# A change to a kernel

A Trainium2 kernel in raw Bass for eight cores. Each change is traced through the code before it is run; then its result is given, and at the end why.

## The inputs

From the reference program:

~~~python
D_MODEL = 1024
BATCH = 1
SEQ = 1024
DEPTH = 1
MIX_WIDTH = D_MODEL
ATTN_WIDTH = MIX_WIDTH // 2
POOL_WIDTH = MIX_WIDTH - ATTN_WIDTH
N_DIFF_HEADS = 4
DIFF_HEAD_DIM = ATTN_WIDTH // N_DIFF_HEADS // 2
DIFF_V_DIM = 2 * DIFF_HEAD_DIM
POOL_WINDOWS = (2, 4, 8, 16)
N_POOL_GROUPS = len(POOL_WINDOWS)
POOL_GROUP_DIM = POOL_WIDTH // N_POOL_GROUPS
IN_WIDTH = 3 * ATTN_WIDTH + POOL_WIDTH
FF_MULTIPLE = 256
D_FF = ((8 * D_MODEL + 3 * FF_MULTIPLE - 1) // (3 * FF_MULTIPLE)) * FF_MULTIPLE
Q_BLOCK = 128
NORM_EPS = 1e-5
kernel_name = "hymba_diffattn_multiscale_pool_block"
_drawn_inputs = setup_inputs
def setup_inputs(seed: int = 0) -> dict:
    key = jax.random.key(seed)
    ks = jax.random.split(key, 14)
    f32 = jnp.float32
    def nrm(k, shape, fan_in):
        return jax.random.normal(k, shape, f32) * (fan_in ** -0.5)
    def gain(k, shape):
        return 1.0 + 0.02 * jax.random.normal(k, shape, f32)
    return {
        "x": jax.random.normal(ks[0], (BATCH, SEQ, D_MODEL), f32),
        "norm1_g": gain(ks[1], (DEPTH, D_MODEL)),
        "w_in": nrm(ks[2], (DEPTH, D_MODEL, IN_WIDTH), D_MODEL),
        "lam_qk": 0.1 * jax.random.normal(ks[3], (DEPTH, 4, DIFF_HEAD_DIM), f32),
        "subln_g": gain(ks[4], (DEPTH, DIFF_V_DIM)),
        "pool_w": nrm(ks[5], (DEPTH, N_POOL_GROUPS, POOL_GROUP_DIM, POOL_GROUP_DIM), POOL_GROUP_DIM),
        "pool_scale": gain(ks[6], (DEPTH, POOL_WIDTH)),
        "w_out": nrm(ks[7], (DEPTH, MIX_WIDTH, D_MODEL), MIX_WIDTH),
        "norm2_g": gain(ks[8], (DEPTH, D_MODEL)),
        "w_gate": nrm(ks[9], (DEPTH, D_MODEL, D_FF), D_MODEL),
        "w_up": nrm(ks[10], (DEPTH, D_MODEL, D_FF), D_MODEL),
        "w_down": nrm(ks[11], (DEPTH, D_FF, D_MODEL), D_FF),
        "final_g": gain(ks[12], (D_MODEL,)),
    }
def setup_inputs(seed=0):
    import zlib
    import numpy as np
    out = dict(_drawn_inputs(seed))
    spreads = {}
    factors = {'lam_qk': 8.0, 'subln_g': 5.884, 'pool_scale': 5.288, 'norm2_g': 5.004, 'final_g': 2.894}
    for name, (base, spread) in spreads.items():
        noise = np.random.default_rng([zlib.crc32(name.encode()), seed]).standard_normal(out[name].shape)
        drawn = base * np.exp(spread * noise) if base else spread * noise
        out[name] = __import__('jax').numpy.asarray(drawn.astype(out[name].dtype))
    for name, factor in factors.items():
        out[name] = (out[name] * factor).astype(out[name].dtype)
    return out
~~~

## The kernel

This version passes the check below. Parts that the changes do not touch are left out, as marked.

~~~python
import math
from contextlib import ExitStack
import numpy as np
import concourse.bass as bass
from concourse import mybir
F32 = mybir.dt.float32
F32R = mybir.dt.float32r
ALU = mybir.AluOpType
ACT = mybir.ActivationFunctionType
CORES = 8
P = 128
BANK = 512
KIB = 1024
SEQ = D = 1024
HD = 64
H = G = 4
FF = 2816
NT = SEQ // P
KD = D // P
HALF = SEQ // 2
ATTN = H * P
POOL_WINDOWS = (2, 4, 8, 16)
NORM_EPS = 1e-5
LAMBDA_INIT = 0.8 - 0.6 * math.exp(-0.3 * 0)
SCALE = HD ** -0.5
MASKED = -1.0e30
LOWEST = -3.0e38
DMA_SCRATCH = 1024
RUNS = 4
RUN = P // RUNS
STRETCH = SEQ // RUNS
HALO = max(POOL_WINDOWS)
SEEN = HALO + RUN
OWN = RUNS * SEEN
OTILE = OWN // 2
SPLIT = 6
FC = 256
NCH = FF // FC
FB = FC // P
GU_SLOTS, DN_SLOTS, DN_HIGH = 5, 4, 3
def hybrid_block(nc, x_all, x_cols, x_own, x_res, w_q, w_k01, w_k23, w_v, w_u, w_out, w_gu, w_dn, g1_col, g2, gf, lam,
                 subln_col, pool_w, pscale_col, q_pos, k_pos, inv_count, out):
    with ExitStack() as ctx:
        def sem(name):
            return ctx.enter_context(nc.semaphore(name))
        def at(name, offset, shape, dt=F32):
            return nc.alloc_sbuf_tensor_at(name, [P, *shape], dt, offset=offset)
        RA = 2 * KIB
        RB = RA + 64 * KIB
        RC = RB + 64 * KIB
        RD = RC + 32 * KIB
        RE = RD + 28 * KIB
        RF = RE + 16 * KIB
# ... lines 54 to 80 left out
        sq_junk = [at("sq_junk0", RD, [D]), at("sq_junk1", RD + 4 * KIB, [D])]
        kpos = at("kpos", RD + 8 * KIB, [SEQ])
        xo_junk_v = at("xo_junk_v", RD + 12 * KIB, [D])
        xo = at("xo", RD + 16 * KIB, [2, D])
        xo_junk = at("xo_junk", RD + 24 * KIB, [D])
        attT_hi = at("attT_hi", RD, [SPLIT, H, P], F32R)
        attT_late = at("attT_late", RD + 12 * KIB, [NT - SPLIT, H, P])
        attT_lo = at("attT_lo", RD + 16 * KIB, [SPLIT, H, P], F32R)
        x2 = at("x2", RD + 24 * KIB, [D])
        k_at = [RD, RD + 4 * KIB, RC + 16 * KIB, RC + 20 * KIB]
        kT = [at(f"kT{h}", o, [SEQ]) for h, o in enumerate(k_at)]
        wq = at("wq", RE, [H, KD, P])
        wu = [at(f"wu{g}", RE + g * 4 * KIB, [KD, P]) for g in range(G)]
        wv = at("wv", RE, [KD, ATTN])
        h2n = at("h2n", RE, [D])
        h2T_hi = at("h2T_hi", RE + 4 * KIB, [KD, P], F32R)
        h2T_lo = at("h2T_lo", RE + 8 * KIB, [KD, P], F32R)
        y_out = at("y_out", RE + 12 * KIB, [D])
        mask = at("mask", RF, [SEQ])
        g2_row = at("g2_row", RF, [D])
        gf_row = at("gf_row", RF, [D])
        rs_row = at("rs_row", RF + 4 * KIB, [SEQ])
        qT = at("qT", RF + 8 * KIB, [H, P])
        mix_hi = at("mix_hi", RF + 4 * KIB, [KD, P], F32R)
        mix_lo = at("mix_lo", RF + 8 * KIB, [KD, P], F32R)
        inv_cnt = at("inv_cnt", RF + 12 * KIB, [G, P])
        ident = at("ident", RF + 14 * KIB, [P])
        small = [RF + 14 * KIB + 512]
        def tiny(name, n):
            offset, small[0] = small[0], small[0] + 32 * -(-n // 8)
            return at(name, offset, [n])
        g1c, pscale, sub_gain = tiny("g1c", KD), tiny("pscale", G), tiny("sub_gain", 2)
# ... lines 113 to 134 left out
        PS = ctx.enter_context(nc.psum_tensor("PS", [P, 8, BANK], F32))
        def bank(b):
            return PS[:, b, :]
        K_BANK = {(0, 0): 0, (0, 1): 1, (1, 0): 2, (1, 1): 3, (2, 0): 4, (2, 1): 5, (3, 0): 4, (3, 1): 5}
        XO_BANK, Q_BANK, S_BANK, T_BANK = 4, 6, 0, 6
        RS_BANK, U_BANK = (7, 5), (4, 5)
        Y_BANK, AT_BANK, A_BANK, H2_BANK, GU_BANK, FT_BANK = 7, 6, 2, 6, 2, 4
        WARM_BANK = 7
        def k_done(h, half):
            return 2 * h + half + 1
        def rooted(t):
            return 1 if t < 4 else 2 if t < 6 else 3
        WO_PARTS = (slice(4, 6), slice(0, 2), slice(2, 4), slice(6, 8))
        LAST_PARTS = (slice(0, HALF), slice(HALF, HALF + 256), slice(HALF + 256, D))
        def out_cols(cols):
            return PS[:, cols.start // BANK, cols.start % BANK:(cols.stop - 1) % BANK + 1]
        def runs(ap):
            return ap.rearrange("p (r n) -> p r n", r=RUNS)
        def u_cols(g):
            return slice(HALO - POOL_WINDOWS[g], SEEN)
# ... lines 155 to 161 left out
        wv_here, x2_here, g2_here, gf_here = sem("wv_here"), sem("x2_here"), sem("g2_here"), sem("gf_here")
        wo_here = [sem(f"wo_here{i}") for i in range(4)]
        gu_here = [[sem(f"gu_here{s}_{i}") for i in range(2)] for s in range(GU_SLOTS)]
        dn_here = [sem(f"dn_here{s}") for s in range(DN_SLOTS)]
        ident_set, mhalf_set, poolc, dvec = sem("ident_set"), sem("mhalf_set"), sem("poolc"), sem("dvec")
        sq_o, sq_o_v, pow_o, xon_ready, xo_mm, hto_a, hto_v = (
            sem("sq_o"), sem("sq_o_v"), sem("pow_o"), sem("xon_ready"), sem("xo_mm"), sem("hto_a"), sem("hto_v"))
        sq_x, pow_x, rs_mm, rs_row_ready = sem("sq_x"), sem("pow_x"), sem("rs_mm"), sem("rs_row_ready")
        xt_hi, xt_lo, hn_hi, hn_lo, hn_late = sem("xt_hi"), sem("xt_lo"), sem("hn_hi"), sem("hn_lo"), sem("hn_late")
        q_mm, qt_ready, u_mm, u_ready = sem("q_mm"), sem("qt_ready"), sem("u_mm"), sem("u_ready")
        lam_ready, lam_a, mask_ready = sem("lam_ready"), sem("lam_a"), sem("mask_ready")
        wk_hi, wk_lo, k_mm, kt_ready = sem("wk_hi"), sem("wk_lo"), sem("k_mm"), sem("kt_ready")
        s_mm, s_read, nb_ready, exp_done, att_ready = (
            sem("s_mm"), sem("s_read"), sem("nb_ready"), sem("exp_done"), sem("att_ready"))
        res_ready, y_mm, y_hi, y_lo = sem("res_ready"), sem("y_mm"), sem("y_hi"), sem("y_lo")
        t_mm, t_hi, t_lo = sem("t_mm"), sem("t_hi"), sem("t_lo")
        z_mm, z_even, z_odd, a_mm = sem("z_mm"), sem("z_even"), sem("z_odd"), sem("a_mm")
        sq_a, sq_a_v, ms_a_ready, pow_a, an_ready, at_mm, at_hi, at_lo = (
            sem("sq_a"), sem("sq_a_v"), sem("ms_a_ready"), sem("pow_a"), sem("an_ready"), sem("at_mm"), sem("at_hi"), sem("at_lo"))
        wo_hi, wo_lo, o_mm = sem("wo_hi"), sem("wo_lo"), sem("o_mm")
        x2_ready, sq_2, pow_2, h2_ready = sem("x2_ready"), sem("sq_2"), sem("pow_2"), sem("h2_ready")
# ... lines 183 to 188 left out
        y_ready = [sem(f"y_ready{i}") for i in range(2)]
        def halves(i):
            return slice(i * HALF, (i + 1) * HALF)
        def block_cols(i):
            return slice(i * P, (i + 1) * P)
        def xt_part(n):
            return (0, halves(n)) if n < 2 else (n - 1, slice(0, SEQ))
# ... lines 196 to 198 left out
            def load_xt(n):
                k, cols = xt_part(n)
                sp.dma_start(xT_raw[:, k, cols], x_cols[k, :, cols]).then_inc(xt_here[n], 16)
            def load_wk01(i):
                ks = slice(2 * i, 2 * i + 2)
                sp.dma_start(wk01_raw[:, ks, :], w_k01[:, ks, :]).then_inc(wk_here[i], 16)
            def load_wk23(h):
                sp.dma_start(wk23_raw[h - 2][:, :, :], w_k23[h - 2]).then_inc(wk_here[2 + h], 16)
            def load_x(t):
                sp.dma_start(xn[:, t, :], x_all[t * P:(t + 1) * P, :]).then_inc(x_here[t], 16)
            def load_wq(h):
                sp.dma_start(wq[:, h, :, :], w_q[:, h, :, :]).then_inc(wq_here[h], 16)
# ... lines 211 to 244 left out
            def load_gu(c):
                if c >= GU_SLOTS:
                    sp.wait_ge(gu_mm, c - GU_SLOTS + 1)
                for i in range(2):
                    ks = slice(4 * i, 4 * i + 4)
                    sp.dma_start(gu_raw[c % GU_SLOTS][:, ks, :], w_gu[c, :, ks, :]).then_inc(gu_here[c % GU_SLOTS][i], 16)
            def load_dn(c):
                if c >= DN_SLOTS:
                    sp.wait_ge(d_mm, c - DN_SLOTS + 1)
                sp.dma_start(dn_raw[c % DN_SLOTS][:, :, :], w_dn[c]).then_inc(dn_here[c % DN_SLOTS], 16)
# ... lines 255 to 278 left out
        def _(gp):
            chain = [0]
            def link(ins):
                chain[0] += 1
                ins.then_inc(poolc, 1)
                gp.wait_ge(poolc, chain[0])
# ... lines 285 to 288 left out
            gp.wait_ge(mhalf_set, 1)
            def root(ss, ms, rs, n, done, rows=slice(0, P)):
                link(nc.gpsimd.tensor_scalar(ms, ss, 1.0 / n, NORM_EPS, ALU.mult, ALU.add))
                nc.gpsimd.tensor_tensor(rs, ms, mhalf[rows, 0:ms.shape[-1]], ALU.pow).then_inc(done, 1)
            rows = slice(0, OTILE)
            gp.wait_ge(sq_o, 1)
# ... lines 295 to 301 left out
            def root_parts(parts, ready, ss, ms, rs, done):
                gp.wait_ge(ready, 1)
                link(nc.gpsimd.tensor_scalar(ms[:, 0:1], ss[:, 0:1], NORM_EPS, None, ALU.add))
                for i in range(1, parts):
                    gp.wait_ge(ready, i + 1)
                    link(nc.gpsimd.tensor_tensor(ms[:, i:i + 1], ms[:, i - 1:i], ss[:, i:i + 1], ALU.add))
                nc.gpsimd.tensor_tensor(rs[:, 0:1], ms[:, parts - 1:parts], mhalf[:, 0:1], ALU.pow).then_inc(done, 1)
# ... lines 309 to 311 left out
        def _(act):
            nc.scalar.preload_act_table_set("natural_log_exp_and_others")
            def high_wk01(i):
                ks = slice(2 * i, 2 * i + 2)
                act.wait_ge(wk_here[i], 16)
                nc.scalar.copy(wk01_high[:, ks, :], wk01_raw[:, ks, :]).then_inc(wk_hi, 1)
            def high_wk23(h):
                act.wait_ge(wk_here[2 + h], 16)
                nc.scalar.copy(wk23_high[h - 2][:, :, :], wk23_raw[h - 2][:, :, :]).then_inc(wk_hi, 1)
            def high_xt(n):
                k, cols = xt_part(n)
                act.wait_ge(xt_here[n], 16)
                nc.scalar.activation(xT_hi[:, k, cols], xT_raw[:, k, cols], ACT.Copy, scale=g1c[:, k:k + 1]).then_inc(xt_hi, 1)
            def square_x(t):
                act.wait_ge(x_here[t], 16)
                if t >= 2:
                    act.wait_ge(sq_x, t - 1)
                nc.scalar.activation(sq_junk[t % 2][:, :], xn[:, t, :], ACT.Square, accum_out=ss_x[:, t:t + 1]).then_inc(sq_x, 1)
            def high_h(t):
                act.wait_ge(pow_x, rooted(t))
                nc.scalar.activation(xn_hi[:, t, :], xn[:, t, :], ACT.Copy, scale=rs_x[:, t:t + 1]).then_inc(hn_hi, 1)
            def copy_rs(i):
                act.wait_ge(rs_mm, i + 1)
                nc.scalar.copy(rs_row[:, halves(i)], bank(RS_BANK[i])).then_inc(rs_row_ready, 1)
            def copy_q(first, last):
                act.wait_ge(q_mm, last + 1)
                nc.scalar.copy(qT[:, first:last + 1, :], bank(Q_BANK)[:, first * P:(last + 1) * P].rearrange(
                    "p (h c) -> p h c", c=P)).then_inc(qt_ready, last + 1 - first)
            def exps(h):
                for r in range(2):
                    i = 2 * h + r
                    act.wait_ge(nb_ready, i + 1)
                    nc.scalar.activation(prob[:, h % 2, r, :], prob[:, h % 2, r, :], ACT.Exp, bias=nbias[:, i:i + 1],
                                         scale=SCALE, accum_out=lsum[:, i:i + 1]).then_inc(exp_done, 1)
            def high_t(h):
                if h == 0:
                    act.wait_ge(s_mm, 2)
                for b in range(2):
                    act.wait_ge(t_mm, 2 * h + b + 1)
                    blocks = bank(T_BANK + b).rearrange("p (n c) -> p n c", c=P)
                    n = min(SPLIT - 4 * b, 4)
                    nc.scalar.copy(attT_hi[:, 4 * b:4 * b + n, h, :], blocks[:, 0:n, :]).then_inc(t_hi, 1)
                    if n < 4:
                        nc.scalar.copy(attT_late[:, :, h, :], blocks[:, n:4, :]).then_inc(t_hi, 1)
            def copy_u(g):
                act.wait_ge(u_mm, g + 1)
                b, i = divmod(g, 2)
                seen = u_cols(g)
                nc.scalar.copy(runs(uT[b][:, i, :])[:, :, seen],
                               runs(bank(U_BANK[b])[:, i * OWN:(i + 1) * OWN])[:, :, seen]).then_inc(u_ready, 1)
            def high_y():
                act.wait_ge(y_mm, 1)
                act.wait_ge(pool_here, 32)
                for g in range(G):
                    nc.scalar.activation(mix_hi[:, H + g, :], bank(Y_BANK)[:, block_cols(g)], ACT.Copy,
                                         scale=pscale[:, g:g + 1]).then_inc(y_hi, 1)
# ... lines 368 to 385 left out
                    k = 2 * b + i
                    nc.scalar.activation(hTo[:, k, :], bank(XO_BANK + b)[:, i * OWN:(i + 1) * OWN], ACT.Copy,
                                         scale=g1c[:, k:k + 1]).then_inc(hto_a, 1)
            for t in range(4, NT):
                square_x(t)
            high_h(0)
            copy_rs(0)
            copy_rs(1)
            copy_q(0, 0)
            high_h(1)
            act.wait_ge(lam_ready, 1)
            nc.scalar.activation(lam_exp[:, :], lam_sum[:, :], ACT.Exp).then_inc(lam_a, 1)
            copy_q(1, 1)
            exps(0)
            high_wk23(3)
            high_h(2)
            exps(1)
            copy_q(2, 3)
            high_h(3)
            high_t(0)
            high_h(4)
            exps(2)
            high_h(5)
            high_t(1)
            copy_u(0)
            exps(3)
            copy_u(1)
            copy_u(2)
            high_t(2)
            copy_u(3)
            high_t(3)
            def high_wo(i):
                act.wait_ge(wo_here[i], 16)
                if i == 3:
                    act.wait_ge(y_mm, 1)
                nc.scalar.copy(wo_high[:, WO_PARTS[i], :], wo_raw[:, WO_PARTS[i], :]).then_inc(wo_hi, 1)
            def high_gu(c, i):
                ks = slice(4 * i, 4 * i + 4)
                act.wait_ge(gu_here[c % GU_SLOTS][i], 16 * (c // GU_SLOTS + 1))
                if c < 2:
                    act.wait_ge(z_mm, KD)
                else:
                    act.wait_ge(gu_mm, c - 1)
                nc.scalar.copy(gu_high[c % 2][:, ks, :], gu_raw[c % GU_SLOTS][:, ks, :]).then_inc(gu_hi, 1)
            nc.scalar.preload_act_table_set("silu_and_others")
            for d in range(0, KD, 2):
# ... lines 432 to 436 left out
            def high_dn(c):
                act.wait_ge(dn_here[c % DN_SLOTS], 16 * (c // DN_SLOTS + 1))
                if c == 0:
                    act.wait_ge(z_mm, KD)
                elif c < DN_HIGH:
                    act.wait_ge(o_mm, 2)
                else:
                    act.wait_ge(d_mm, c - DN_HIGH + 1)
                nc.scalar.copy(dn_high[c % DN_HIGH][:, :, :], dn_raw[c % DN_SLOTS][:, :, :]).then_inc(dn_hi, 1)
            high_gu(0, 0)
            act.wait_ge(a_mm, 1)
# ... lines 448 to 455 left out
            def high_h2(i):
                act.wait_ge(h2_mm, i + 1)
                nc.scalar.copy(h2T_hi[:, 4 * i:4 * i + 4, :],
                               bank(H2_BANK + i).rearrange("p (n c) -> p n c", c=P)).then_inc(h2_hi, 1)
            def square_x2(i):
                act.wait_ge(x2_ready, i + 1)
                nc.scalar.activation(y_out[:, halves(i)], x2[:, halves(i)], ACT.Square, scale=D ** -0.5,
                                     accum_out=ss_2[:, i:i + 1]).then_inc(sq_2, 1)
# ... lines 464 to 470 left out
            def silu(c):
                act.wait_ge(gu_mm, c + 1)
                if c >= 2:
                    act.wait_ge(gated_ready, c - 1)
                nc.scalar.activation(silu_g[:, c % 2, :], bank(GU_BANK + c % 2)[:, 0:FC], ACT.Silu,
                                     scale=rs_2[:, 0:1]).then_inc(silu_done, 1)
            def high_act(c):
                act.wait_ge(ft_mm, c + 1)
                if c >= 2:
                    act.wait_ge(d_mm, c - 1)
                nc.scalar.copy(act_hi[:, c % 2, :], bank(FT_BANK + c % 2)[:, 0:FC]).then_inc(act_hi_ready, 1)
# ... lines 482 to 496 left out
            act.wait_ge(y_gain, len(LAST_PARTS))
            nc.scalar.activation(y_out[:, halves(1)], y_out[:, halves(1)], ACT.Copy, scale=rs_3[:, 0:1]).then_inc(y_ready[1], 1)
        @block.vector
        def _(ve):
            chain = [0]
            def link(ins):
                chain[0] += 1
                ins.then_inc(dvec, 1)
                ve.wait_ge(dvec, chain[0])
            def low_wk01(i):
                ks = slice(2 * i, 2 * i + 2)
                ve.wait_ge(wk_hi, i + 1)
                nc.vector.tensor_tensor(wk01_low[:, ks, :], wk01_raw[:, ks, :], wk01_high[:, ks, :].bitcast(F32),
                                        ALU.subtract).then_inc(wk_lo, 1)
            def low_wk23(h):
                ve.wait_ge(wk_hi, 3 + h)
                nc.vector.tensor_tensor(wk23_low[h - 2][:, :, :], wk23_raw[h - 2][:, :, :],
                                        wk23_high[h - 2][:, :, :].bitcast(F32), ALU.subtract).then_inc(wk_lo, 1)
            def low_xt(n):
                k, cols = xt_part(n)
                ve.wait_ge(xt_hi, n + 1)
                nc.vector.scalar_tensor_tensor(out=xT_lo[:, k, cols], in0=xT_raw[:, k, cols], scalar=g1c[:, k:k + 1],
                                               in1=xT_hi[:, k, cols].bitcast(F32), op0=ALU.mult,
                                               op1=ALU.subtract).then_inc(xt_lo, 1)
            def low_h(t):
                ve.wait_ge(hn_hi, t + 1)
                nc.vector.scalar_tensor_tensor(out=xn_lo[:, t, :], in0=xn[:, t, :], scalar=rs_x[:, t:t + 1],
                                               in1=xn_hi[:, t, :].bitcast(F32), op0=ALU.mult,
                                               op1=ALU.subtract).then_inc(hn_lo, 1)
            def late_h(t):
                ve.wait_ge(pow_x, rooted(t))
                nc.vector.tensor_scalar(xn[:, t, :], xn[:, t, :], rs_x[:, t:t + 1], None, ALU.mult).then_inc(hn_late, 1)
            def scaled_kt(h, half):
                ve.wait_ge(k_mm, k_done(h, 1 if h == 2 else half))
                ve.wait_ge(rs_row_ready, half + 1)
                nc.vector.tensor_tensor(kT[h][:, halves(half)], bank(K_BANK[h, half]), rs_row[:, halves(half)],
                                        ALU.mult).then_inc(kt_ready, 1)
            def pooling(g):
                w = POOL_WINDOWS[g]
                u = runs(uT[g // 2][:, g % 2, :])
                first = HALO - w + 2
                ve.wait_ge(u_ready, g + 1)
                link(nc.vector.tensor_tensor(win[0][:, :, first:SEEN], u[:, :, first:SEEN], u[:, :, first - 1:SEEN - 1], ALU.add))
                a, reach = 0, 2
                while reach < w:
                    first += reach
                    link(nc.vector.tensor_tensor(win[1 - a][:, :, first:SEEN], win[a][:, :, first:SEEN],
                                                 win[a][:, :, first - reach:SEEN - reach], ALU.add))
                    a, reach = 1 - a, 2 * reach
                mean = win[1 - a][:, :, HALO:SEEN]
                link(nc.vector.tensor_tensor(mean, win[a][:, :, HALO:SEEN], runs(inv_cnt[:, g, :]), ALU.mult))
                nc.vector.tensor_tensor(runs(resid[:, g, :]), mean, u[:, :, HALO:SEEN], ALU.subtract).then_inc(res_ready, 1)
                ve.wait_ge(res_ready, g + 1)
            def mask_max(h):
                ve.wait_ge(s_mm, h + 1)
                if h >= 2:
                    ve.wait_ge(t_mm, 2 * (h - 1))
                for r in range(2):
                    i = 2 * h + r
                    nc.vector.tensor_tensor_reduce(
                        out=prob[:, h % 2, r, :],
                        in0=PS[:, S_BANK + 2 * r:S_BANK + 2 * r + 2, :].rearrange("p b n -> p (b n)"),
                        in1=mask[:, :], scale=1.0, scalar=LOWEST, op0=ALU.add, op1=ALU.max,
                        accum_out=smax[:, i:i + 1]).then_inc(s_read, 1)
                    ve.wait_ge(s_read, i + 1)
                    nc.vector.tensor_scalar(nbias[:, i:i + 1], smax[:, i:i + 1], -SCALE, None, ALU.mult).then_inc(nb_ready, 1)
            def combine(h):
                ve.wait_ge(exp_done, 2 * h + 1)
                link(nc.vector.tensor_scalar(l1_lam[:, h:h + 1], lsum[:, 2 * h:2 * h + 1], neg_lam[:, 0:1], None, ALU.mult))
                ve.wait_ge(exp_done, 2 * h + 2)
                link(nc.vector.reciprocal(rl2[:, h:h + 1], lsum[:, 2 * h + 1:2 * h + 2]))
                link(nc.vector.tensor_tensor(cc[:, h:h + 1], rl2[:, h:h + 1], l1_lam[:, h:h + 1], ALU.mult))
                for b in range(2):
                    nc.vector.scalar_tensor_tensor(out=prob[:, h % 2, 0, halves(b)], in0=prob[:, h % 2, 1, halves(b)],
                                                   scalar=cc[:, h:h + 1], in1=prob[:, h % 2, 0, halves(b)], op0=ALU.mult,
                                                   op1=ALU.add).then_inc(att_ready, 1)
            def low_t(h):
                for b in range(2):
                    n = min(SPLIT - 4 * b, 4)
                    ve.wait_ge(t_hi, 3 * h + (3 if b else 1))
                    blocks = bank(T_BANK + b).rearrange("p (n c) -> p n c", c=P)[:, 0:n, :]
                    nc.vector.tensor_tensor(attT_lo[:, 4 * b:4 * b + n, h, :], blocks,
                                            attT_hi[:, 4 * b:4 * b + n, h, :].bitcast(F32), ALU.subtract).then_inc(t_lo, 1)
            low_wk01(0)
            low_xt(0)
# ... lines 582 to 592 left out
            for i in range(2):
                nc.vector.tensor_scalar(xo[0:OTILE, i, :], xo[0:OTILE, i, :], rs_o[0:OTILE, i:i + 1], None,
                                        ALU.mult).then_inc(xon_ready, 1)
            low_wk23(2)
            for b in range(2, 4):
                ve.wait_ge(xo_mm, b + 1)
                for i in range(2):
                    k = 2 * b + i
                    nc.vector.tensor_scalar(hTo[:, k, :], bank(XO_BANK + b)[:, i * OWN:(i + 1) * OWN], g1c[:, k:k + 1], None,
                                            ALU.mult).then_inc(hto_v, 1)
            for t in range(SPLIT, NT):
                late_h(t)
            low_h(0)
            for h in range(2):
                for half in range(2):
                    scaled_kt(h, half)
            ve.wait_ge(consts_here, 16 * 4)
            nc.vector.tensor_scalar(mask[:, :], kpos[:, :], qpos[:, 0:1], MASKED, ALU.is_gt, ALU.mult).then_inc(mask_ready, 1)
            for r in range(2):
                link(nc.vector.tensor_tensor(lam_pr[:, r, :], lam_in[:, 2 * r, :], lam_in[:, 2 * r + 1, :], ALU.mult))
                link(nc.vector.reduce_sum(lam_sum[:, r:r + 1], lam_pr[:, r, :], mybir.AxisListType.X))
            nc.vector.tensor_scalar(sub_gain[:, 0:1], sub_gain[:, 1:2], 1.0 - LAMBDA_INIT, None, ALU.mult).then_inc(lam_ready, 1)
            ve.wait_ge(lam_ready, 1)
            ve.wait_ge(mask_ready, 1)
            mask_max(0)
            ve.wait_ge(lam_a, 1)
            link(nc.vector.tensor_scalar(neg_lam[:, 1:2], lam_exp[:, 1:2], -LAMBDA_INIT, None, ALU.add))
            link(nc.vector.tensor_tensor(neg_lam[:, 0:1], neg_lam[:, 1:2], lam_exp[:, 0:1], ALU.subtract))
            low_h(1)
            combine(0)
            low_wk23(3)
            scaled_kt(2, 0)
            scaled_kt(2, 1)
            mask_max(1)
            low_h(2)
            combine(1)
            low_t(0)
            low_h(3)
            scaled_kt(3, 0)
            mask_max(2)
            low_h(4)
            combine(2)
            scaled_kt(3, 1)
            low_t(1)
            mask_max(3)
            low_h(5)
            combine(3)
            low_t(2)
            low_t(3)
            l1 = lsum[:, :].rearrange("p (h r) -> p h r", r=2)[:, :, 0]
            nc.vector.scalar_tensor_tensor(out=eps_l[:, :], in0=l1, scalar=NORM_EPS, in1=l1, op0=ALU.mult, op1=ALU.mult)
            ve.wait_ge(inv_here, 16)
            pooling(0)
            pooling(1)
            def low_wo(i):
                ve.wait_ge(wo_hi, i + 1)
                nc.vector.tensor_tensor(wo_low[:, WO_PARTS[i], :], wo_raw[:, WO_PARTS[i], :],
                                        wo_high[:, WO_PARTS[i], :].bitcast(F32), ALU.subtract).then_inc(wo_lo, 1)
            def low_gu(c, i):
                ks = slice(4 * i, 4 * i + 4)
                ve.wait_ge(gu_hi, 2 * c + i + 1)
                nc.vector.tensor_tensor(gu_low[c % GU_SLOTS][:, ks, :], gu_raw[c % GU_SLOTS][:, ks, :],
                                        gu_high[c % 2][:, ks, :].bitcast(F32), ALU.subtract).then_inc(gu_lo, 1)
            for d in range(1, KD, 2):
                ve.wait_ge(z_mm, d + 1)
                nc.vector.tensor_scalar(zT[:, d, :], bank(d % 2), g1c[:, d:d + 1], None, ALU.mult).then_inc(z_odd, 1)
                if d == 1:
                    pooling(2)
                    pooling(3)
                if d == 5:
                    ve.wait_ge(y_hi, G)
                    for g in range(G):
                        nc.vector.scalar_tensor_tensor(out=mix_lo[:, H + g, :], in0=bank(Y_BANK)[:, block_cols(g)],
                                                       scalar=pscale[:, g:g + 1], in1=mix_hi[:, H + g, :].bitcast(F32),
                                                       op0=ALU.mult, op1=ALU.subtract).then_inc(y_lo, 1)
                if d >= 3:
                    low_wo(d // 2 - 1)
# ... lines 670 to 690 left out
            def residual(i):
                ve.wait_ge(o_mm, i + 1)
                nc.vector.tensor_tensor(x2[:, halves(i)], bank(i), x2[:, halves(i)], ALU.add).then_inc(x2_ready, 1)
                ve.wait_ge(x2_ready, i + 1)
                nc.vector.tensor_tensor(h2n[:, halves(i)], x2[:, halves(i)], g2_row[:, halves(i)], ALU.mult).then_inc(h2_ready, 1)
            def low_h2(i):
                ve.wait_ge(h2_hi, i + 1)
                nc.vector.tensor_tensor(h2T_lo[:, 4 * i:4 * i + 4, :], bank(H2_BANK + i).rearrange("p (n c) -> p n c", c=P),
                                        h2T_hi[:, 4 * i:4 * i + 4, :].bitcast(F32), ALU.subtract).then_inc(h2_lo, 1)
# ... lines 700 to 707 left out
            def low_dn(c):
                ve.wait_ge(dn_hi, c + 1)
                nc.vector.tensor_tensor(dn_low[c % DN_SLOTS][:, :, :], dn_raw[c % DN_SLOTS][:, :, :],
                                        dn_high[c % DN_HIGH][:, :, :].bitcast(F32), ALU.subtract).then_inc(dn_lo, 1)
            low_dn(0)
            ve.wait_ge(pow_2, 1)
            def low_act(c):
                ve.wait_ge(act_hi_ready, c + 1)
                nc.vector.tensor_tensor(act_lo[:, c % 2, :], bank(FT_BANK + c % 2)[:, 0:FC], act_hi[:, c % 2, :].bitcast(F32),
                                        ALU.subtract).then_inc(act_lo_ready, 1)
# ... lines 718 to 733 left out
            def last_sum(i):
                ve.wait_ge(d_mm, NCH + LAST_PARTS[i].start // HALF)
                cols = LAST_PARTS[i]
                nc.vector.tensor_tensor(x2[:, cols], out_cols(cols), x2[:, cols], ALU.add).then_inc(y_sum, 1)
            def last_gain(i):
                ve.wait_ge(y_sum, i + 1)
                cols = LAST_PARTS[i]
                nc.vector.tensor_tensor(y_out[:, cols], x2[:, cols], gf_row[:, cols], ALU.mult).then_inc(y_gain, 1)
# ... lines 742 to 751 left out
        def _(pe):
            def three(dst, a_hi, a_lo, b_hi, b_lo, start, stop):
                nc.tensor.matmul(dst, a_hi, b_hi, start=start, stop=False)
                nc.tensor.matmul(dst, a_hi, b_lo, start=False, stop=False)
                return nc.tensor.matmul(dst, a_lo, b_hi, start=False, stop=stop)
            def two_halves(banks, a_hi, a_lo, b_hi, b_lo, start, stop):
                for a, b, first, last in ((a_hi, b_hi, start, False), (a_hi, b_lo, False, False), (a_lo, b_hi, False, stop)):
                    mm = [nc.tensor.matmul(bank(banks + i), a, b[:, halves(i)], start=first, stop=last) for i in range(2)]
                return mm
            def keep_warm(n, b=WARM_BANK):
                for _ in range(n):
                    nc.tensor.matmul(bank(b)[:, 0:P], ident[:, :], ident[:, :], start=True, stop=True)
            def transpose_own():
                pe.wait_ge(xon_ready, 2)
                for b in range(4):
                    for i in range(2):
                        for a in range(2):
                            c0 = i * OWN + a * OTILE
                            tr = nc.tensor.transpose(bank(XO_BANK + b)[:, c0:c0 + OTILE], xo[0:OTILE, a, block_cols(2 * b + i)],
                                                     ident[0:OTILE, 0:OTILE])
                    tr.then_inc(xo_mm, 1)
            def first_keys():
                four = [(h, half) for h in range(2) for half in range(2)]
                for half in range(2):
                    pe.wait_ge(wk_hi, 1)
                    pe.wait_ge(xt_hi, half + 1)
                    for h in range(2):
                        nc.tensor.matmul(bank(K_BANK[h, half]), wk01_high[:, 0, block_cols(h)], xT_hi[:, 0, halves(half)],
                                         start=True, stop=False)
                pe.wait_ge(wk_lo, 1)
                for h, half in four:
                    nc.tensor.matmul(bank(K_BANK[h, half]), wk01_low[:, 0, block_cols(h)], xT_hi[:, 0, halves(half)],
# ... lines 784 to 788 left out
                for k in range(1, KD):
                    if k == KD - 1:
                        transpose_own()
                    pe.wait_ge(wk_lo, k // 2 + 1)
                    pe.wait_ge(xt_lo, k + 2)
                    for h, half in four:
                        mm = three(bank(K_BANK[h, half]), wk01_high[:, k, block_cols(h)], wk01_low[:, k, block_cols(h)],
                                   xT_hi[:, k, halves(half)], xT_lo[:, k, halves(half)], False, k == KD - 1)
                        if k == KD - 1:
                            mm.then_inc(k_mm, 1)
            def keys(h, half, first=0, last=KD):
                pe.wait_ge(wk_lo, 3 + h)
                for k in range(first, last):
                    mm = three(bank(K_BANK[h, half]), wk23_high[h - 2][:, k, :], wk23_low[h - 2][:, k, :],
                               xT_hi[:, k, halves(half)], xT_lo[:, k, halves(half)], k == 0, k == KD - 1)
                if last == KD:
                    mm.then_inc(k_mm, 1)
            def queries(h):
                pe.wait_ge(wq_here[h], 16)
                for k in range(KD):
                    mm = nc.tensor.matmul(bank(Q_BANK)[:, block_cols(h)], wq[:, h, k, :], runs(hTo[:, k, :])[:, :, HALO:SEEN],
                                          start=k == 0, stop=k == KD - 1)
                mm.then_inc(q_mm, 1)
            def spread_roots(i):
                pe.wait_ge(pow_x, rooted(4 * i + 3))
                for j in range(4):
                    t = 4 * i + j
                    tr = nc.tensor.transpose(bank(RS_BANK[i])[:, block_cols(j)], rs_x[:, t:t + 1].to_broadcast([P, P]), ident[:, :])
                tr.then_inc(rs_mm, 1)
            def scores(h):
                pe.wait_ge(qt_ready, h + 1)
                if h > 0:
                    pe.wait_ge(s_read, 2 * h)
                for half in range(2):
                    pe.wait_ge(kt_ready, k_done(max(h, 1), 1))
                    for r in range(2):
                        rows = slice(r * HD, (r + 1) * HD)
                        mm = nc.tensor.matmul(bank(S_BANK + 2 * r + half), qT[rows, h, :], kT[h][rows, halves(half)],
                                              start=True, stop=True)
                mm.then_inc(s_mm, 1)
            def transpose_att(h):
                for b in range(2):
                    pe.wait_ge(att_ready, 2 * h + b + 1)
                    if h == 0:
                        pe.wait_ge(qt_ready, H)
                        pe.wait_ge(rs_row_ready, 2)
                    else:
                        pe.wait_ge(t_lo, 2 * (h - 1) + b + 1)
                    for i in range(4):
                        tr = nc.tensor.transpose(bank(T_BANK + b)[:, block_cols(i)], prob[:, h % 2, 0, block_cols(4 * b + i)],
                                                 ident[:, :])
                    tr.then_inc(t_mm, 1)
            def pool_in(g):
                b, i = divmod(g, 2)
                seen = u_cols(g)
                pe.wait_ge(wu_here[g], 16)
                if i == 1:
                    pe.wait_ge(u_ready, g)
                dst = runs(bank(U_BANK[b])[:, i * OWN:(i + 1) * OWN])[:, :, seen]
                for k in range(KD):
                    mm = nc.tensor.matmul(dst, wu[g][:, k, :], runs(hTo[:, k, :])[:, :, seen],
                                          start=k == 0, stop=k == KD - 1)
                mm.then_inc(u_mm, 1)
            def pool_out():
                pe.wait_ge(res_ready, G)
                pe.wait_ge(pool_here, 32)
                for g in range(G):
                    mm = nc.tensor.matmul(bank(Y_BANK)[:, block_cols(g)], pw[:, g, :], resid[:, g, :], start=True, stop=True)
                mm.then_inc(y_mm, 1)
            pe.wait_ge(ident_set, 1)
            keep_warm(16)
# ... lines 860 to 868 left out
            keys(2, 1, 0, 2)
            scores(0)
            pe.wait_ge(qt_ready, 1)
            queries(1)
            keys(2, 1, 2)
            scores(1)
            pe.wait_ge(qt_ready, 2)
            queries(2)
            queries(3)
            pe.wait_ge(kt_ready, k_done(2, 0))
            keys(3, 0, 0, 2)
            transpose_att(0)
            keys(3, 0, 2)
            scores(2)
            keys(3, 1)
            transpose_att(1)
            pe.wait_ge(kt_ready, k_done(3, 0))
            pool_in(0)
            scores(3)
            pool_in(1)
            pool_in(2)
            transpose_att(2)
            pool_in(3)
            transpose_att(3)
            def z_copied(d):
                pe.wait_ge(z_odd if d % 2 else z_even, d // 2 + 1)
            def att_h(d):
                dst = bank(d % 2).rearrange("p (h q) -> p h q", h=H)
                for kb in range(NT):
# ... lines 898 to 909 left out
                    else:
                        mm = nc.tensor.matmul(dst[:, :, q0:P], xn[:, kb, ds], attT_late[:, kb - SPLIT, :, q0:P],
                                              start=False, stop=kb == NT - 1)
                mm.then_inc(z_mm, 1)
            def values(d):
                z_copied(d)
                for h in range(H):
                    mm = nc.tensor.matmul(bank(A_BANK + h)[:, 0:P], zT[:, d, block_cols(h)], wv[:, d, block_cols(h)],
                                          start=d == 0, stop=d == KD - 1)
                if d == KD - 1:
                    mm.then_inc(a_mm, 1)
            pe.wait_ge(s_read, 2 * H)
            att_h(0)
            att_h(1)
            pe.wait_ge(wv_here, 16)
            pe.wait_ge(u_ready, G)
            for d in range(2, KD):
                z_copied(d - 2)
# ... lines 928 to 933 left out
            def out_project(e, i, start, stop):
                return three(bank(i), mix_hi[:, e, :], mix_lo[:, e, :], wo_high[:, e, halves(i)], wo_low[:, e, halves(i)],
                             start, stop)
            def out_pool(e):
                for i in range(2):
                    out_project(e, i, e == H, False)
# ... lines 940 to 958 left out
            def transpose_h2(i):
                pe.wait_ge(h2_ready, i + 1)
                if i == 0:
                    pe.wait_ge(at_lo, 1)
                for k in range(4):
                    tr = nc.tensor.transpose(bank(H2_BANK + i)[:, block_cols(k)], h2n[:, block_cols(4 * i + k)], ident[:, :])
                tr.then_inc(h2_mm, 1)
            def gate_up(c):
                if c >= 2:
                    pe.wait_ge(gated_ready, c - 1)
                for k in range(KD):
                    if k % 4 == 0:
                        pe.wait_ge(gu_lo, 2 * c + k // 4 + 1)
                    mm = three(bank(GU_BANK + c % 2), h2T_hi[:, k, :], h2T_lo[:, k, :], gu_high[c % 2][:, k, :],
                               gu_low[c % GU_SLOTS][:, k, :], k == 0, k == KD - 1)
                mm.then_inc(gu_mm, 1)
# ... lines 975 to 989 left out
            def transpose_act(c):
                pe.wait_ge(gated_ready, c + 1)
                if c >= 2:
                    pe.wait_ge(act_lo_ready, c - 1)
                for f in range(FB):
                    tr = nc.tensor.transpose(bank(FT_BANK + c % 2)[:, block_cols(f)], gated[:, c % 2, block_cols(f)], ident[:, :])
                tr.then_inc(ft_mm, 1)
# ... lines 997 to 1027 left out
def kernel(x, norm1_g, w_in, lam_qk, subln_g, pool_w, pool_scale, w_out, norm2_g, w_gate, w_up, w_down, final_g):
    import concourse.bacc as bacc
    from concourse.bass_utils import run_bass_kernel_spmd
    def lay(a):
        return np.ascontiguousarray(np.asarray(a, dtype=np.float32))
    def by_rows(w):
        return lay(w.reshape(KD, P, -1).transpose(1, 0, 2))
    def by_block(w):
        return lay(w.reshape(KD, P, H, P).transpose(1, 2, 0, 3))
    rows = lay(x)[0]
# ... lines 1038 to 1076 left out
    args = [nc.dram_tensor(name, list(maps[0][name].shape), F32, kind="ExternalInput").ap() for name in order]
    out = nc.dram_tensor("out_rows", [P, D], F32, kind="ExternalOutput").ap()
# ... lines 1079 to 1085 left out
~~~

## The check

Each version is built for the chip and then run in the instruction-level simulator with its race detector on. The run must end, and the outputs must be finite and agree with the reference within bounds. A version can fail by a data race, a semaphore race, a deadlock, NaN or inf, wrong values, a read of memory that it has not written, or a refusal by the build. The simulator fills memory that was never written with NaN and refuses most reads of bytes that still belong to an earlier tile. The race detector takes semaphore waits and drains, with what follows from them, as order. Queue order serves between TensorE's matmuls and transposes, except in the row-tile case below; on another engine it does not order a compute instruction's write after an earlier compute instruction's read, whatever the distance. It also counts as data races, when nothing orders them, two engines on one PSUM bank and 32-partition quadrant, reads included; two matmuls from different row tiles of one tiling mode into one bank and quadrant; and two Pool instructions in which different Q7 cores both read or both write the same 16 partitions, the cores being counted from each operand's start partition. A wait on an engine's compute instruction covers its earlier compute instructions. Most reads of SBUF or PSUM bytes last written under another tensor's name are refused, padding included.

## Change 1, to the kernel above

~~~diff
--- before.py
+++ after.py
@@ -87,8 +87,10 @@
         attT_late = at("attT_late", RD + 12 * KIB, [NT - SPLIT, H, P])
         attT_lo = at("attT_lo", RD + 16 * KIB, [SPLIT, H, P], F32R)
         x2 = at("x2", RD + 24 * KIB, [D])
-        k_at = [RD, RD + 4 * KIB, RC + 16 * KIB, RC + 20 * KIB]
+        k_at = [RD, RD + 4 * KIB, RC + 16 * KIB, RC + 24 * KIB]
         kT = [at(f"kT{h}", o, [SEQ]) for h, o in enumerate(k_at)]
+        kT_lo = [at(f"kT_lo{h}", o, [SEQ], F32R) for h, o in enumerate(k_at)]
+        kT_hi = [at(f"kT_hi{h}", o, [SEQ], F32R) for h, o in enumerate([RD + 16 * KIB, RD + 20 * KIB, RC + 20 * KIB, RC + 28 * KIB])]
         wq = at("wq", RE, [H, KD, P])
         wu = [at(f"wu{g}", RE + g * 4 * KIB, [KD, P]) for g in range(G)]
         wv = at("wv", RE, [KD, ATTN])
@@ -100,7 +102,8 @@
         g2_row = at("g2_row", RF, [D])
         gf_row = at("gf_row", RF, [D])
         rs_row = at("rs_row", RF + 4 * KIB, [SEQ])
-        qT = at("qT", RF + 8 * KIB, [H, P])
+        qT_hi = at("qT_hi", RF + 8 * KIB, [H, P], F32R)
+        qT_lo = at("qT_lo", RF + 10 * KIB, [H, P], F32R)
         mix_hi = at("mix_hi", RF + 4 * KIB, [KD, P], F32R)
         mix_lo = at("mix_lo", RF + 8 * KIB, [KD, P], F32R)
         inv_cnt = at("inv_cnt", RF + 12 * KIB, [G, P])
@@ -168,9 +171,10 @@
             sem("sq_o"), sem("sq_o_v"), sem("pow_o"), sem("xon_ready"), sem("xo_mm"), sem("hto_a"), sem("hto_v"))
         sq_x, pow_x, rs_mm, rs_row_ready = sem("sq_x"), sem("pow_x"), sem("rs_mm"), sem("rs_row_ready")
         xt_hi, xt_lo, hn_hi, hn_lo, hn_late = sem("xt_hi"), sem("xt_lo"), sem("hn_hi"), sem("hn_lo"), sem("hn_late")
-        q_mm, qt_ready, u_mm, u_ready = sem("q_mm"), sem("qt_ready"), sem("u_mm"), sem("u_ready")
+        q_mm, qt_hi, qt_ready, u_mm, u_ready = sem("q_mm"), sem("qt_hi"), sem("qt_ready"), sem("u_mm"), sem("u_ready")
         lam_ready, lam_a, mask_ready = sem("lam_ready"), sem("lam_a"), sem("mask_ready")
-        wk_hi, wk_lo, k_mm, kt_ready = sem("wk_hi"), sem("wk_lo"), sem("k_mm"), sem("kt_ready")
+        wk_hi, wk_lo, k_mm, kt_f, kt_hi, kt_ready = (
+            sem("wk_hi"), sem("wk_lo"), sem("k_mm"), sem("kt_f"), sem("kt_hi"), sem("kt_ready"))
         s_mm, s_read, nb_ready, exp_done, att_ready = (
             sem("s_mm"), sem("s_read"), sem("nb_ready"), sem("exp_done"), sem("att_ready"))
         res_ready, y_mm, y_hi, y_lo = sem("res_ready"), sem("y_mm"), sem("y_hi"), sem("y_lo")
@@ -335,8 +339,14 @@
                 nc.scalar.copy(rs_row[:, halves(i)], bank(RS_BANK[i])).then_inc(rs_row_ready, 1)
             def copy_q(first, last):
                 act.wait_ge(q_mm, last + 1)
-                nc.scalar.copy(qT[:, first:last + 1, :], bank(Q_BANK)[:, first * P:(last + 1) * P].rearrange(
-                    "p (h c) -> p h c", c=P)).then_inc(qt_ready, last + 1 - first)
+                nc.scalar.copy(qT_hi[:, first:last + 1, :], bank(Q_BANK)[:, first * P:(last + 1) * P].rearrange(
+                    "p (h c) -> p h c", c=P)).then_inc(qt_hi, last + 1 - first)
+            def high_kt(h):
+                for half in range(2):
+                    act.wait_ge(kt_f, k_done(h, half))
+                    if h == 3:
+                        act.wait_ge(k_mm, 2 * H)
+                    nc.scalar.copy(kT_hi[h][:, halves(half)], kT[h][:, halves(half)]).then_inc(kt_hi, 1)
             def exps(h):
                 for r in range(2):
                     i = 2 * h + r
@@ -392,21 +402,25 @@
             copy_rs(0)
             copy_rs(1)
             copy_q(0, 0)
+            high_kt(0)
+            high_kt(1)
             high_h(1)
             act.wait_ge(lam_ready, 1)
             nc.scalar.activation(lam_exp[:, :], lam_sum[:, :], ACT.Exp).then_inc(lam_a, 1)
             copy_q(1, 1)
             exps(0)
             high_wk23(3)
+            high_kt(2)
+            exps(1)
             high_h(2)
-            exps(1)
             copy_q(2, 3)
             high_h(3)
             high_t(0)
             high_h(4)
             exps(2)
+            high_kt(3)
+            high_t(1)
             high_h(5)
-            high_t(1)
             copy_u(0)
             exps(3)
             copy_u(1)
@@ -527,10 +541,19 @@
                 ve.wait_ge(pow_x, rooted(t))
                 nc.vector.tensor_scalar(xn[:, t, :], xn[:, t, :], rs_x[:, t:t + 1], None, ALU.mult).then_inc(hn_late, 1)
             def scaled_kt(h, half):
-                ve.wait_ge(k_mm, k_done(h, 1 if h == 2 else half))
+                ve.wait_ge(k_mm, k_done(h, 1 if h >= 2 else half))
                 ve.wait_ge(rs_row_ready, half + 1)
                 nc.vector.tensor_tensor(kT[h][:, halves(half)], bank(K_BANK[h, half]), rs_row[:, halves(half)],
-                                        ALU.mult).then_inc(kt_ready, 1)
+                                        ALU.mult).then_inc(kt_f, 1)
+            def low_kt(h):
+                for half in range(2):
+                    ve.wait_ge(kt_hi, k_done(h, half))
+                    nc.vector.tensor_tensor(kT_lo[h][:, halves(half)], kT[h][:, halves(half)],
+                                            kT_hi[h][:, halves(half)].bitcast(F32), ALU.subtract).then_inc(kt_ready, 1)
+            def low_q(first, last):
+                ve.wait_ge(qt_hi, last + 1)
+                nc.vector.tensor_tensor(qT_lo[:, first:last + 1, :], bank(Q_BANK)[:, first * P:(last + 1) * P].rearrange(
+                    "p (h c) -> p h c", c=P), qT_hi[:, first:last + 1, :].bitcast(F32), ALU.subtract).then_inc(qt_ready, last + 1 - first)
             def pooling(g):
                 w = POOL_WINDOWS[g]
                 u = runs(uT[g // 2][:, g % 2, :])
@@ -606,6 +629,9 @@
             for h in range(2):
                 for half in range(2):
                     scaled_kt(h, half)
+                if h == 0:
+                    low_q(0, 0)
+                low_kt(h)
             ve.wait_ge(consts_here, 16 * 4)
             nc.vector.tensor_scalar(mask[:, :], kpos[:, :], qpos[:, 0:1], MASKED, ALU.is_gt, ALU.mult).then_inc(mask_ready, 1)
             for r in range(2):
@@ -621,18 +647,22 @@
             low_h(1)
             combine(0)
             low_wk23(3)
+            low_q(1, 1)
             scaled_kt(2, 0)
             scaled_kt(2, 1)
+            low_kt(2)
             mask_max(1)
             low_h(2)
+            low_q(2, 3)
             combine(1)
             low_t(0)
             low_h(3)
-            scaled_kt(3, 0)
             mask_max(2)
             low_h(4)
             combine(2)
+            scaled_kt(3, 0)
             scaled_kt(3, 1)
+            low_kt(3)
             low_t(1)
             mask_max(3)
             low_h(5)
@@ -821,10 +851,12 @@
                     pe.wait_ge(s_read, 2 * h)
                 for half in range(2):
                     pe.wait_ge(kt_ready, k_done(max(h, 1), 1))
-                    for r in range(2):
-                        rows = slice(r * HD, (r + 1) * HD)
-                        mm = nc.tensor.matmul(bank(S_BANK + 2 * r + half), qT[rows, h, :], kT[h][rows, halves(half)],
-                                              start=True, stop=True)
+                    for a, b, first, last in ((qT_hi, kT_hi[h], True, False), (qT_hi, kT_lo[h], False, False),
+                                              (qT_lo, kT_hi[h], False, True)):
+                        for r in range(2):
+                            rows = slice(r * HD, (r + 1) * HD)
+                            mm = nc.tensor.matmul(bank(S_BANK + 2 * r + half), a[rows, h, :], b[rows, halves(half)],
+                                                  start=first, stop=last)
                 mm.then_inc(s_mm, 1)
             def transpose_att(h):
                 for b in range(2):
@@ -875,14 +907,14 @@
             pe.wait_ge(qt_ready, 2)
             queries(2)
             queries(3)
-            pe.wait_ge(kt_ready, k_done(2, 0))
+            pe.wait_ge(kt_f, k_done(2, 0))
             keys(3, 0, 0, 2)
             transpose_att(0)
             keys(3, 0, 2)
             scores(2)
             keys(3, 1)
             transpose_att(1)
-            pe.wait_ge(kt_ready, k_done(3, 0))
+            pe.wait_ge(kt_f, k_done(3, 0))
             pool_in(0)
             scores(3)
             pool_in(1)
~~~

### Trace

1. Hunks in order.
 - k_at: kT3 moves from RC+20K to RC+24K. New names: kT_lo (F32R, same bytes as kT), and kT_hi at RD+16K, RD+20K, RC+20K, RC+28K.
 - qT becomes qT_hi (RF+8K) and qT_lo (RF+10K), 2 KiB each.
 - Semaphores qt_hi, kt_f and kt_hi are added.
 - ACT: copy_q fills qT_hi and counts qt_hi; high_kt is new; high_kt calls are inserted, and exps(1)/high_h(2) and high_t(1)/high_h(5) are swapped.
 - DVE: scaled_kt counts kt_f; low_kt and low_q are new and count kt_ready and qt_ready; scaled_kt(3,0) moves behind combine(2).
 - PE: scores runs three F32R products per bank; two bank waits change from kt_ready to kt_f.

2. Does in-place kT → kT_lo lose data or break naming? For each half, scaled_kt writes kT (kt_f). ACT waits `kt_f, k_done(h, half)` and copies to kT_hi (kt_hi). DVE waits `kt_hi, k_done(h, half)`, then reads kT and kT_hi and writes kT_lo over exactly the same elements. Halves are disjoint, so half 1 is still named kT when it is read. PE reads only kT_lo and kT_hi, each last written under that name. DVE's read of its own kT goes through kt_f and kt_hi, so a semaphore path covers it. This closes.

3. Do the counts match? DVE calls scaled_kt in the order (0,0),(0,1),(1,0),(1,1),(2,0),(2,1),(3,0),(3,1), so kt_f runs 1..8 as k_done numbers it. high_kt(0..3) and low_kt(0..3) keep that order. qt_hi goes 1, 2, 4 and low_q waits 1, 2, 4, leaving qt_ready at 1, 2, 4. scores(2) waits 3 and scores(3) waits 4, both met by 4. Each semaphore has one incrementing engine.

4. Is kT_hi0/1 over xo (RD+16K..24K) safe? xo is last read by PE in transpose_own, issued before the k = 7 matmuls that raise k_mm. kt_f 1 follows k_mm 1, so ACT's write is ordered. Later attT_lo covers RD+16K..28K: low_t(0) writes it on DVE after mask_max(1), which waits `s_mm, h + 1` = 2, so scores(0) and scores(1) have finished with kT_hi0/1. DVE's own reads of them in low_kt precede kt_ready 4, which scores(1) awaited before raising s_mm. attT_hi over kT_lo0/1 is held by ACT's `act.wait_ge(s_mm, 2)`.

5. Is the RC half safe? scaled_kt(2,·) waits k_mm 6, and kT_hi2 follows through kt_f 5. Every head-2 key matmul is done by then, and low_wk23(3) precedes kt_f 5 on DVE. kT3 and kT_hi3 wait k_mm 8, so all key matmuls are done. The maps of wk23 and prob are in lines left out. The sizes fit: in-place low parts would make wk23 16 KiB, which these waits suit.

6. Who else might use RC+24K..32K between k_mm 8 and scores(3)? copy_u(0) writes uT in that interval, and SP loads start around it. Both placements are left out, so nothing printed shows a clash. This remains an unknown.

7. qT_lo at RF+10K..12K lies between qT_hi and inv_cnt. mix_lo[H+g] covers it later, written by DVE after mask_max(3) waited s_mm 4. That closes the overwrite.

8. Bank 6: copy_q reads, and low_q reads after qt_hi, so ACT and DVE are ordered. queries(1) waits qt_ready 1, queries(2) waits 2, and transpose_att(0) waits `qt_ready, H`. A count of qt_ready now implies both reads are over.

9. Key banks: keys(3,0) into bank 4 waits kt_f 5, the read by scaled_kt(2,0). keys(3,1) into bank 5 comes after scores(2), which waited kt_ready 6, later than scaled_kt(2,1). pool_in(0) into bank 4 waits kt_f 7. pool_in(2) into bank 5 follows scores(3), which waited kt_ready 8. scores(0) into banks 0..3 waits kt_ready 4, after all four scaled_kt reads.

10. scores: do row tiles share a bank? r=0 (rows 0-63) writes bank `half` and r=1 (rows 64-127) writes bank `2 + half`, in all three passes. Each bank sees one row tile, with start on the first product and stop on the third. The Trainium skill's PSUM page says `first_mm` clears one bank's bits over the written quadrants, and the interleaved group is in another bank, so no partial sum is lost. Operands on both sides are F32R in SBUF, 128 by 512 at most.

11. Deadlock, first part. DVE low_q(0,0) needs copy_q(0,0), which ACT reaches before high_kt(0). low_kt(1) needs high_kt(1), which precedes ACT's lam_ready wait. lam_ready and mask_max(0) come after low_kt(1) on DVE, with kt_ready 4 and qt_ready 1 letting scores(0) run. PE's queries(1) gives q_mm 2, ACT's copy_q(1,1) and exps(0) run, then combine(0), high_wk23(3) and low_wk23(3).

12. Middle. scaled_kt(2,·) needs k_mm 6 from keys(2,1,2), which needs no new result. high_kt(2) sits before exps(1), and low_kt(2) before mask_max(1), so neither waits on the other's later work. scores(1) needs qt_ready 2, raised by low_q(1,1) before. After mask_max(1), ACT runs exps(1), high_h(2) and copy_q(2,3); DVE's low_h(2) and low_q(2,3) follow in the same order. queries(2,3) needed qt_ready 2. transpose_att(0) gets qt_ready 4 and att_ready 2, feeding high_t(0) and low_t(0).

13. Last trip. mask_max(2) needs s_mm 3 and t_mm 2; PE has issued both. exps(2) then lets combine(2) run. scaled_kt(3,0) needs k_mm 8 from keys(3,1), which PE reaches after scores(2) with no wait on head 3. high_kt(3) follows exps(2) on ACT; low_kt(3) gets kt_hi 8. transpose_att(1) needs att_ready 4 and t_lo 2, both earlier. high_t(1) gives t_hi 4..6 for low_t(1). PE passes kt_f 7, then scores(3) on kt_ready 8; mask_max(3) follows low_t(1), with t_mm 4 already raised. pool_in(1) waits copy_u(0), which stands before exps(3). No cycle appears.

14. Legality: low_q has one PSUM input and one SBUF input on VectorE; low_kt has two SBUF inputs starting at partition 0. The PSUM page allows one PSUM tensor input. All new outputs are 4-byte SBUF. Space: no region end moves, and three semaphores are added.

15. Accuracy: hi·hi + hi·lo + lo·hi drops only lo·lo, the form `three` uses for the keys themselves. A softmax over SCALE-weighted scores gains no new coarse step.

16. Weighing: no printed line yields a fault. The riskiest new access is kT3/kT_hi3 in RC+24K..32K. Against the key matmuls, `act.wait_ge(k_mm, 2 * H)` and scaled_kt's k_done(3,1) close it. Against pooling buffers and late loads the map is not printed, so some doubt remains. The forecast is a pass.

Verdict before the run: it passes the check (chance of passing: 71 in 100).

### Result

The version passed the check. It also gave the right result on a Trainium2 chip.

## Why change 1 passed

A near version deadlocked:

~~~text
DeadlockException: Deadlock detected!
simulate(): machine quiescent with 17 timeline(s) still parked — deadlock:
  Core 0: PE waits for DVE, DVE waits for ACT, ACT waits for PE.
  Core 0: PE is stuck at I-1430 (EventSemaphore, just before kernel.py:870): qt_ready (Sem181) is 2 and must be >= 4. DVE I-841 (TensorTensor, kernel.py:555) would add 2, but comes 3 instructions after I-837, where DVE is stuck.
~~~

From that version to this one:

~~~diff
--- before.py
+++ after.py
@@ -654,7 +654,7 @@
             mask_max(1)
             low_h(2)
+            low_q(2, 3)
             combine(1)
             low_t(0)
-            low_q(2, 3)
             low_h(3)
             mask_max(2)
~~~

The change could most easily have broken at the new DVE producer of `qt_ready`. Before it, ACT's `copy_q` raised that count. Now `low_q(2, 3)` raises it to 4 from DVE's in-order queue, and PE's `transpose_att(0)` waits `pe.wait_ge(qt_ready, H)`, that is 4, before it writes bank 6, which `low_q` reads.

The line that keeps it right is the placement of `low_q(2, 3)` ahead of `combine(1)` and `low_t(0)`. There it needs only `qt_hi` 4 from `copy_q(2, 3)`, which needs `q_mm` 4. PE raises that in `queries(2)` and `queries(3)`, before `transpose_att(0)`.

In the near version `low_q(2, 3)` stood after `low_t(0)`. The message shows PE stuck with `qt_ready` at 2, needing 4, and DVE I-841, which adds 2, behind the stuck I-837. I-837 is likely the first wait of `low_t(0)`, on `t_hi` 1; the message does not name the semaphore. `high_t(0)` on ACT would raise it, but waits `t_mm` 1 from the stuck `transpose_att(0)`. That gives the printed cycle PE, DVE, ACT, PE.

The deciding rule comes from the code and the message: the increment that a stuck PE needs must not sit on a queue behind a wait fed by what that PE issues only after the wait where it is stuck.

The trace in hindsight. The forecast was right. Step 12 decided it: it placed `low_q(2, 3)` right after `low_h(2)` and had `transpose_att(0)` get `qt_ready` 4 before feeding `high_t(0)`. It did not say that `low_t(0)` must come later, which the near version shows.

Step 13's "with no wait on head 3" leaves out one wait: `keys` waits `wk_lo` at 3+3 = 6, raised by `low_wk23(3)`. That precedes `scaled_kt(2, 0)` on DVE, and `keys(3, 0, 0, 2)` has already met it, so nothing blocks.

Step 5's "would make wk23 16 KiB" is a guess about a left-out map, and step 6 rests on left-out placements. The pass shows no clash there in the simulator, though not the size of wk23; the chip run showed a right result.

To carry over. When a change moves the increment of an existing semaphore from one engine to another, walk the new engine's queue ahead of that increment and check that no earlier wait there depends on an engine already waiting for it.
